# A change to a kernel

A Trainium2 kernel in raw Bass. Each change is traced through the code before it is run; then its result is given, and at the end why.

## The inputs

From the reference program:

~~~python
D_MODEL = 1024
BATCH = 1
SEQ = 512
DEPTH = 2
HEAD_DIM = 64
N_HEADS = D_MODEL // HEAD_DIM
N_MIXERS = 4
GROUP_HEADS = N_HEADS // N_MIXERS
GROUP_WIDTH = GROUP_HEADS * HEAD_DIM
D_FF = 4 * D_MODEL
NORM_EPS = 1e-6
Q_BLOCK = 128
NEG_INF = -1e30
FORCE = 1e30
TINY = 1e-30
N_BUCKETS = 32
MAX_DISTANCE = 128
N_BIAS_HEADS = 3 * GROUP_HEADS
MOBA_BLOCK = 256
MOBA_TOPK = 3
MOBA_Q_CHUNK = 64
NSA_KV_DIM = HEAD_DIM
CMP_LEN = 32
CMP_STRIDE = 16
CMP_HIDDEN = 256
SLC_LEN = 64
SLC_TOPN = 4
WINDOW = 512
DIFF_HALF = HEAD_DIM // 2
SPLIT_SIZES = ((GROUP_WIDTH,) * 3
               + (GROUP_WIDTH,) * 3
               + (GROUP_WIDTH,)
               + (NSA_KV_DIM,) * 6
               + (3 * GROUP_HEADS,)
               + (GROUP_WIDTH,) * 3)
D_IN = sum(SPLIT_SIZES)
D_FF_2 = 2816
D_POOL = 256
POOL_WINDOWS = (2, 4, 8, 16)
POOL_GROUP = D_POOL // len(POOL_WINDOWS)
D_CONV = 256
CONV_WIDTH = 3
NA_HEADS = 8
NA_HEAD_DIM = 64
D_NA = NA_HEADS * NA_HEAD_DIM
def setup_inputs(seed=0):
    out = dict(first_inputs(seed))
    for name, value in second_inputs(seed + 1).items():
        if name != "x":
            out[name + "_2"] = value
    return out
def setup_inputs(seed=0):
    import zlib
    import numpy as np
    out = dict(_drawn_inputs(seed))
    spreads = {}
    factors = {'cmp_pos_k': 23.094,
     'cmp_pos_v': 3.044,
     'diff_lambda': 15.2,
     'pool_scale_2': 3.249,
     'rpb_2': 64.0}
    for name, (base, spread) in spreads.items():
        noise = np.random.default_rng([zlib.crc32(name.encode()), seed]).standard_normal(out[name].shape)
        drawn = base * np.exp(spread * noise) if base else spread * noise
        out[name] = jnp.asarray(drawn.astype(out[name].dtype))
    for name, factor in factors.items():
        out[name] = (out[name] * factor).astype(out[name].dtype)
    return out
~~~

## The kernel

This version passes the check below. Parts that the changes do not touch are left out, as marked.

~~~python
import math
from collections import namedtuple
from contextlib import ExitStack
import numpy as np
import concourse.bass as bass
from concourse import mybir
ALU = mybir.AluOpType
ACT = mybir.ActivationFunctionType
AX = mybir.AxisListType
F32 = mybir.dt.float32
F32R = mybir.dt.float32r
P = 128
DEPTH = 2
SEQ = 512
D_MODEL = 1024
NT = SEQ // P
NC = D_MODEL // P
HEAD = 64
# ... lines 19 to 33 left out
DIFF_HALF = HEAD // 2
# ... lines 35 to 55 left out
SLOTS = 4
BLOCKS_AT = 12 * SEQ
PIECE = NC * P
# ... lines 59 to 72 left out
GP_SETUP = NC // 2
# ... lines 74 to 77 left out
GP_NA = GP_FFN
# ... lines 79 to 99 left out
STATS = 8
# ... lines 101 to 165 left out
def emit(nc, x_in, weights, const_in, bucket_in, par1_in, par2_in, table_in, rpb_in, out):
    with ExitStack() as ctx:
        def sb(name, shape, dtype=F32):
            return ctx.enter_context(nc.sbuf_tensor(name, shape, dtype))
        def sem(name):
            return ctx.enter_context(nc.semaphore(name))
        bias_rows = nc.dram_tensor("bias_rows", (12, SEQ + P), F32, kind="Internal").ap()
        bias_scratch = nc.dram_tensor("bias_scratch", (12, P, SEQ + P), F32, kind="Internal").ap()
        xT = sb("xT", [P, NC, SEQ])
# ... lines 175 to 177 left out
        opH = sb("opH", [P, NC, SEQ], F32R)
        opL = sb("opL", [P, NC, SEQ], F32R)
        wraw = sb("wraw", [P, SLOTS, PIECE])
        wH = sb("wH", [P, SLOTS, PIECE], F32R)
# ... lines 182 to 188 left out
        with ExitStack() as blocks_ctx:
            blocks_ctx.enter_context(nc.sbuf_tensor("below_blocks", [P, BLOCKS_AT], F32))
            blk = blocks_ctx.enter_context(nc.sbuf_tensor("blk", [P, CMP_LEN, 2 * HEAD], F32R))
            blkH, blkL = blk[:, :, 0:HEAD], blk[:, :, HEAD:2 * HEAD]
        with ExitStack() as scaled_ctx:
            scaled_ctx.enter_context(nc.sbuf_tensor("below_scaled", [P, 16 * SEQ], F32))
            scaledL = scaled_ctx.enter_context(nc.sbuf_tensor("scaledL", [P, NC, SEQ], F32R))
        big = sb("big", [P, 32 * SEQ])
        rows = sb("rows", [P, 2, SEQ])
# ... lines 198 to 202 left out
        with ExitStack() as centre_ctx:
            centre = centre_ctx.enter_context(nc.sbuf_tensor("centre", [P, SEQ], F32R))
# ... lines 205 to 211 left out
        ident, ones = c("ident"), c("ones")
# ... lines 213 to 275 left out
        chunk_squares = space[:, 28:30, :]
        stat = rows[:, 1, :]
        square_sum, variance = space[:, 30, :], space[:, 31, :]
# ... lines 279 to 293 left out
        eps_norm, eps_ln, one_col = bit(1), bit(1), bit(1)
# ... lines 295 to 302 left out
        def bank(name):
            return ctx.enter_context(nc.psum_tensor(name, [P, SEQ], F32))
        acc = [bank("acc0"), bank("acc1")]
        scp = [bank("score0"), bank("score1")]
        trp = [bank("trans0"), bank("trans1")]
        outp, spare = bank("outp"), bank("spare")
        w_loaded = [sem(f"w_loaded{s}") for s in range(SLOTS)]
        pieces_done, half_streamed = sem("pieces_done"), sem("half_streamed")
        evacuated = [sem("evacuated0"), sem("evacuated1")]
        const_rest = sem("const_rest")
        const_loaded, table_loaded = sem("const_loaded"), sem("table_loaded")
        x_loaded = [sem(f"x_loaded{t}") for t in range(NT)]
        par_loaded, rpb_loaded = sem("par_loaded"), sem("rpb_loaded")
        split_done, high_done = sem("split_done"), sem("high_done")
        op_raw, op_hi, op_lo = sem("op_raw"), sem("op_hi"), sem("op_lo")
# ... lines 318 to 325 stand in the diff
        pe_end, act_end, dve_end, pool_end = sem("pe_end"), sem("act_end"), sem("dve_end"), sem("pool_end")
        x_turned, vec_ready, vec_copied, tab_set = (sem("x_turned"), sem("vec_ready"), sem("vec_copied"),
                                                            sem("tab_set"))
        scaled_hi, scaled_lo, out_done = sem("scaled_hi"), sem("scaled_lo"), sem("out_done")
        squared, summed, rstd_ready = sem("squared"), sem("summed"), sem("rstd_ready")
        chunk_squared, square_added = sem("chunk_squared"), sem("square_added")
        stat_ready, ln_stat_ready = sem("stat_ready"), sem("ln_stat_ready")
        ln_summed, ln_squared, ln_var, ln_rstd, ln_scaled = (
            sem("ln_summed"), sem("ln_squared"), sem("ln_var"), sem("ln_rstd"), sem("ln_scaled"))
# ... lines 335 to 337 left out
        bias_loaded = [None if a is None else sem(f"bias_loaded{n}") for n, a in enumerate(stage_bias)]
# ... lines 339 to 361 left out
        def settle(eng, *waits):
            waits = [(s, eng.compute_val(value)) for s, value in waits]
            eng.wait_ge(const_loaded, 16)
            for s, value in waits:
                eng.wait_ge(s, value)
        def begin(eng, stage):
            settle(eng, *[(end, stage) for end in (pe_end, act_end, dve_end, pool_end)])
        def finish(eng, end):
            eng.drain().then_inc(end, 1)
        out_banks = [acc + trp, [spare, outp, scp[1], scp[0]]]
        def out_rows(half, t):
            return big[:, (2 * t + half) * SEQ:(2 * t + half + 1) * SEQ]
        def x_bank(t, half):
# ... lines 375 to 380 stand in the diff
            return bank[:, :].rearrange("p (k s) -> p k s", k=SLOTS)
        @block.sync
        def _(sp):
            first = CONST["neg_rows"][1]
            sp.dma_start(const[:, 0:first], const_in[:, 0:first]).then_inc(const_loaded, 16)
            def piece(offset, width, slot, split):
                if split is not None:
                    sp.wait_ge(split_done, split)
# ... lines 389 to 391 left out
            for t in range(NT):
                if t < SLOTS - 1:
                    piece(t * size, PIECE, t, None)
                sp.dma_start(big[:, t * D_MODEL:(t + 1) * D_MODEL], x_in[t * P:(t + 1) * P, :]).then_inc(x_loaded[t], 16)
# ... lines 396 to 402 left out
            for n in range(SLOTS, 6 * SLOTS):
# ... lines 404 to 407 left out
                elif n >= 2 * SLOTS and n % 2 == 0:
# ... lines 409 to 413 left out
            for n, r_gu in zip(PARTS2, R_GU):
# ... lines 415 to 429 left out
            for half, t, copied in [(0, t, (out_copied[0], t + 1)) for t in range(NT)] + [
# ... lines 431 to 433 left out
                cols = slice(half * SEQ, (half + 1) * SEQ)
                sp.dma_start(out[t * P:(t + 1) * P, cols], out_rows(half, t)).then_inc(stored, 16)
            sp.wait_ge(stored, 2 * NT * 16)
        @block.tensor
        def _(pe):
            def product(slot, rnd, accum, n=NC, hi=opH, lo=opL, ready=None):
                pe.wait_ge(split_done, rnd * SLOTS + slot + 1)
# ... lines 441 to 447 left out
                mm.then_inc(pieces_done, 1)
            def group(j, rnd, gp, n=NC, hi=opH, lo=opL, ready=None):
                pe.wait_ge(evacuated[j % 2], gp + j // 2)
                product(j, rnd, acc[j % 2], n, hi, lo, ready)
            def four(rnd, gp, n=NC, hi=opH, lo=opL, ready=None):
                for j in range(SLOTS):
                    group(j, rnd, gp, n, hi, lo, ready if j == 0 else None)
# ... lines 455 to 458 left out
            def first_groups(n, rnd, gp, banks, folded=None):
                for j in range(2):
                    pe.wait_ge(evacuated[j], gp)
                pe.wait_ge(split_done, rnd * SLOTS + len(banks))
                for k in range(NC):
                    pe.wait_ge(op_hi, n * NC + (k + 1))
                    w = slice(k * P, (k + 1) * P)
                    for j, bank in enumerate(banks):
                        pe.matmul(bank[:, :], wH[:, j, w], opH[:, k, :], start=k == 0, stop=False)
                        if j != folded:
                            pe.matmul(bank[:, :], wL[:, j, w], opH[:, k, :], start=False, stop=False)
                for j, bank in enumerate(banks):
                    for k in range(NC):
                        pe.wait_ge(op_lo, n * NC + (k + 1))
                        mm = pe.matmul(bank[:, :], wH[:, j, k * P:(k + 1) * P], opL[:, k, :],
                                       start=False, stop=k == NC - 1)
                    mm.then_inc(pieces_done, 1)
            def centred_group(d, rounds, gp, n, hi, lo, m):
                rnd, slot, accum = rounds + d // SLOTS, d % SLOTS, acc[d % 2][:, :]
                pe.wait_ge(evacuated[d % 2], gp + d // 2)
                pe.wait_ge(split_done, rnd * SLOTS + (slot + 1))
                for k in range(n):
                    w = slice(k * P, (k + 1) * P)
                    pe.matmul(accum, wH[:, slot, w], hi[:, k, :], start=k == 0, stop=False)
                    pe.matmul(accum, wH[:, slot, w], lo[:, k, :], start=False, stop=False)
                    pe.matmul(accum, wL[:, slot, w], hi[:, k, :], start=False, stop=False)
                    if d == 2 and k == n - 4:
                        pe.wait_ge(evacuated[0], gp + 1)
                        pe.matmul(scp[0][:, :], ones, xT[:, 0, :], start=True, stop=True).then_inc(centre_summed, 1)
                if d == 2:
                    pe.wait_ge(centre_ready, m + 1)
                    pe.matmul(scp[1][:, :], share[:, :], centre[:, :], start=True, stop=True
                              ).then_inc(centre_out, 1)
                pe.matmul(accum, share[:, :], centre[:, :], start=False, stop=True).then_inc(pieces_done, 1)
# ... lines 493 to 499 stand in the diff
                keep_warm(rnd, 3)
                pe.wait_ge(last_squared, last)
                pe.matmul(scp[0][:, :], ones, last_square, start=False, stop=True).then_inc(summed, 1)
                keep_warm(rnd, 13)
                finish(pe, pe_end)
# ... lines 505 to 515 stand in the diff
                    pass
            def half_of(a, hh):
                return a[HEAD * hh:HEAD * (hh + 1)]
            def q_tile(hh, t, q=qT):
                return half_of(q, hh)[:, t * P:(t + 1) * P]
            def v_head(hh, v=v_nat):
                return lambda j: v[:, j, HEAD * hh:HEAD * (hh + 1)]
            def three(accum, slot, w, k, first, last, hi=opH, lo=opL):
                pe.matmul(accum, wH[:, slot, w], hi[:, k, :], start=first, stop=False)
                pe.matmul(accum, wH[:, slot, w], lo[:, k, :], start=False, stop=False)
                return pe.matmul(accum, wL[:, slot, w], hi[:, k, :], start=False, stop=last)
            def attention(layer):
                at = layer * MAPS1
                done, gp = layer * (ROUNDS1 * SLOTS), layer * GPS1 + GP_SETUP
                def open_piece(name):
                    m = A_BANK[name]
                    pe.wait_ge(evacuated[m % 2], gp + m // 2)
                    pe.wait_ge(split_done, done + (A_AT[name] + 1))
                    return A_AT[name] % SLOTS, acc[m % 2][:, :]
                def piece(name, cuts=(2, 5, NC - 1)):
                    slot, to = open_piece(name)
                    order = MIX_ORDER if name == STREAM[-1] else range(NC)
                    for n, k in enumerate(order):
                        mm = three(to, slot, slice(k * P, (k + 1) * P), k, n == 0, n == NC - 1)
                        if n == NC - 1:
                            mm.then_inc(pieces_done, 1)
                        elif name == STREAM[-1] and n == OUT_A - 1:
# ... lines 543 to 548 left out
                def landed(name):
                    m = A_BANK[name]
                    pe.wait_ge(evacuated[m % 2], gp + (m // 2 + 1))
# ... lines 552 to 559 left out
                def compress(n):
                    slot = A_AT[f"C{n}"] % SLOTS
                    pe.wait_ge(split_done, done + (A_AT[f"C{n}"] + 1))
# ... lines 563 to 568 left out
                    mm.then_inc(pieces_done, 1)
# ... lines 570 to 695 left out
                def out_group(d, order, first_block, first_piece, m):
                    pe.wait_ge(evacuated[m % 2], gp + m // 2)
                    for n, k in enumerate(order):
                        block = first_block + n
                        index = R_ATT * SLOTS + first_piece + block // NC
                        if block % NC == 0 or n == 0:
                            pe.wait_ge(split_done, done + (index + 1))
# ... lines 703 to 706 left out
                        if block % NC == NC - 1:
                            mm.then_inc(pieces_done, 1)
# ... lines 709 to 743 left out
            def na_piece(layer, n):
                pe.wait_ge(evacuated[n % 2], layer * GPS2 + (GP_B2 + GP_NA + n // 2))
                pe.wait_ge(split_done, layer * (ROUNDS2 * SLOTS) + ((ROUND_B2 + ROUND_NA) * SLOTS + n + 1))
                slot, accum = n % SLOTS, acc[n % 2][:, :]
                for k in range(NC):
# ... lines 749 to 752 left out
                    if k == NC - 1:
                        mm.then_inc(pieces_done, 1)
# ... lines 755 to 761 left out
            def neighbourhood(layer):
# ... lines 763 to 765 left out
                gp = layer * GPS2 + (GP_B2 + GP_NA)
                def scores(u):
# ... lines 768 to 770 left out
                    if t == 0:
                        for name in (f"q{pair}", f"k{pair}"):
                            pe.wait_ge(evacuated[NA_AT[name] % 2], gp + (NA_AT[name] // 2 + 1))
# ... lines 774 to 842 left out
            def turn_x(t):
                pe.wait_ge(x_loaded[t], 16)
                for k in range(NC):
                    half = k // SLOTS
                    if t >= 2 and k % SLOTS == 0:
                        pe.wait_ge(evacuated[half], t - 1)
# ... lines 849 to 876 left out
            for layer in range(DEPTH):
# ... lines 878 to 882 left out
                pe.matmul(scp[0][:, :], ones, stat, start=True, stop=True).then_inc(summed, 1)
# ... lines 884 to 909 left out
            for k in range(NC):
                half = k // SLOTS
                pe.wait_ge(out_ready, max(k + 1, half * (SLOTS + 2)))
                for t in range(NT):
                    mm = pe.transpose(out_banks[half][t][:, k % SLOTS * P:(k % SLOTS + 1) * P],
                                      xT[:, k, t * P:(t + 1) * P], ident)
# ... lines 916 to 918 left out
        def _(act):
            def copy(to, src, scale=1.0):
                return act.activation(to, src, ACT.Copy, scale=scale)
            def power(rs, src, scale, eps, n_ready):
                act.activation(rs, src, ACT.Ln, scale=scale, bias=eps)
                act.drain()
                act.activation(rs, rs, ACT.Exp, scale=-0.5).then_inc(n_ready, 1)
            def op_high(src, k, n=None):
                if n is not None:
                    act.wait_ge(op_raw, n * NC + k + 1)
                copy(opH[:, k, :], src[:, k, :]).then_inc(op_hi, 1)
            def norm(n):
                act.wait_ge(summed, n + 1)
                power(rows[:, 0, :], scp[0][:, :], 1.0 / D_MODEL, eps_norm, rstd_ready)
# ... lines 933 to 935 left out
            def centred_squares(m, gp, rounds):
                def next_high(d):
                    rnd, slot = rounds + d // SLOTS, d % SLOTS
                    act.wait_ge(w_loaded[slot], rnd * 16 + 32)
                    act.wait_ge(pieces_done, rnd * SLOTS + (slot + 1))
                    copy(wH[:, slot, :], wraw[:, slot, :]).then_inc(next_rounded, 1)
                next_high(0)
                next_high(1)
                act.wait_ge(centre_summed, m + 1)
                copy(centre[:, :], scp[0][:, :], -1.0 / P).then_inc(centre_ready, 1)
                next_high(2)
                for k in range(NC):
                    if 3 <= k < NC - 1:
# ... lines 949 to 971 stand in the diff
                finish(act, act_end)
            def load_t5(to, head, heads, loaded):
                act.dma_start(to, bass.AP(bias_scratch.tensor, head * (P * (SEQ + P)) + (P - 1),
                                          [[SEQ + P - 1, P], [P * (SEQ + P), heads], [1, SEQ]])
                              ).then_inc(loaded, 16)
            def load_stage_bias(stage):
                first = {0: HEADS, 4: 2 * HEADS, 6: 0}[stage // 2 * 2]
                load_t5(stage_bias[stage], first + stage % 2 * 2, 2, bias_loaded[stage])
            def attention(layer):
                at = layer * MAPS1
                done = layer * (ROUNDS1 * SLOTS)
                def high_for(n):
                    slot = n % SLOTS
                    settle(act, (w_loaded[slot], layer * (ROUNDS1 * 16) + (n // SLOTS * 16 + 32)),
                           (pieces_done, done + (n + 1)))
                    copy(wH[:, slot, :], wraw[:, slot, :]).then_inc(high_done, 1)
                def out_of(name):
                    m = A_BANK[name]
                    act.wait_ge(pieces_done, done + (A_AT[name] + 1))
                    scale = 1.0
                    if name[0] == "v":
                        to = vT
                    elif name[0] in "qk":
                        core = int(name[1])
                        to = cores[core]["qk".index(name[0])]
                        if name[0] == "q":
                            scale = (DIFF_HALF if core in (2, 3) else HEAD) ** -0.5
                    elif name[0] == "p":
                        to, scale = side[:, 4 + int(name[1]), :], HEAD ** -0.5
                    else:
                        to = side[:, "cswg".index(name), :]
                    src = trp[m % 2] if name in "wg" else acc[m % 2]
                    copy(to, src[:, :], scale).then_inc(evacuated[m % 2], 1)
                    if name[0] == "v":
                        act.drain().then_inc(v_ready, 1)
                def values_by_key(core):
                    act.wait_ge(v_turned, layer * 6 + (core + 1))
                    copy(flat2(cores[core][2]), spare[:, :]).then_inc(v_copied, 1)
# ... lines 1010 to 1021 left out
                act.activation(gates, outp[:, :].rearrange("p (t g) -> p t g", t=NT)[:, :, 0:12], ACT.Exp,
                               scale=-1.0).then_inc(gate_exp, 1)
# ... lines 1024 to 1030 left out
                act.wait_ge(pieces_done, done + (A_AT["C7"] + 1))
                copy(rows[:, 1, 0:CMP_HIDDEN], scp[0][:, 0:CMP_HIDDEN]).then_inc(hid_out, 1)
# ... lines 1033 to 1040 left out
                act.activation(gt[:, :, 0:N_CMP], gx[:, :, 0:N_CMP], ACT.Square).then_inc(hid_sq, 1)
                act.wait_ge(hid_poly, layer + 1)
                act.activation(gt[:, :, 0:N_CMP], gt[:, :, 0:N_CMP], ACT.Exp,
                               scale=-2.0 * math.sqrt(2.0 / math.pi)).then_inc(hid_exp, 1)
# ... lines 1045 to 1071 left out
                def exponential(u):
                    x, pb = UNITS[u], 2 * SLOT_OF[u]
                    width = tiles_of(x)
                    if x.kind == "stick":
# ... lines 1076 to 1083 left out
                        act.activation(t, t, ACT.Ln, bias=one_col).then_inc(exped, 2)
# ... lines 1085 to 1104 left out
                def mix_high(n):
# ... lines 1106 to 1108 left out
                    elif n == OUT_A:
                        act.wait_ge(pieces_done, done + R_ATT * SLOTS)
# ... lines 1111 to 1114 left out
                    copy(opH[:, k, :], mixT[:, k, :]).then_inc(mix_hi, 1)
                for i in range(N_STEPS):
# ... lines 1117 to 1137 left out
                    for pair in range(PAIRS):
                        if i == LAST[4 + pair] + 4:
                            act.wait_ge(stage_read, layer * STAGES_A + (5 + pair))
                            act.activation(rows[:, 0, :], mixT[:, 6 + pair, :], ACT.Square).then_inc(df_sq, 1)
# ... lines 1142 to 1166 left out
            def neighbourhood(layer):
                mb = layer * (2 * NA_UNITS) + DEPTH * MAPS1
                tb = layer * (2 * NA_UNITS) + DEPTH * TRS1
                def out_of(n):
                    name = NA_ORDER[n]
                    act.wait_ge(pieces_done, layer * (ROUNDS2 * SLOTS) + ((ROUND_B2 + ROUND_NA) * SLOTS + n + 1))
                    q, kk, _ = na_qkv(int(name[1]))
                    src, done = (outp if n == 2 else acc[n % 2])[:, :], evacuated[n % 2]
                    by_row = src.rearrange("p (r c) -> p r c", r=GRID_H)
                    if name[0] == "q":
                        copy(q.rearrange("p (t r c) -> p r t c", r=GRID_H, t=NT),
                             src.rearrange("p (r t c) -> p r t c", r=GRID_H, t=NT), HEAD ** -0.5).then_inc(done, 1)
                    elif name[0] == "k":
                        copy(kk.rearrange("p (c r) -> p r c", r=GRID_H), by_row).then_inc(done, 1)
                    elif name[0] == "v":
                        copy(vT.rearrange("p (c r) -> p r c", r=GRID_H), by_row).then_inc(done, 1)
                        act.drain().then_inc(v_ready, 1)
                    else:
                        copy(side[:, int(name[1]), :], src).then_inc(done, 1)
                def values_by_key(pair):
                    act.wait_ge(v_turned, layer * NA_PAIRS + (DEPTH * 6 + pair + 1))
                    copy(flat2(na_qkv(pair)[2]), spare[:, :]).then_inc(v_copied, 1)
                def exponential(u):
                    width = NA_KEYS[u % NT]
                    for hh in range(2):
# ... lines 1192 to 1195 left out
                        act.activation(prob[:, m % 4, 0:width], score[:, hh, 0:width], ACT.Exp,
                                       bias=negmax[:, m % STATS:m % STATS + 1], scale=-1.0,
# ... lines 1198 to 1222 left out
            def ffn(stage, rounds, count, m, at, which):
                def gate(r, j, src):
                    settle(act, (pieces_done, r * SLOTS + rounds * SLOTS + 2 * j + 1),
                           *[(evacuated[1], r * 2 + count)][j:])
                    act.activation(evac[:, j, :], src[:, :], ACT.Silu).then_inc(evacuated[0], 1)
# ... lines 1228 to 1250 left out
            for t in range(NT):
                act.wait_ge(x_turned, 2 * t + 1)
                act.activation(x_part(squares, t, 0), by_chunk(x_bank(t, 0)), ACT.Square).then_inc(squared, 1)
                copy(x_part(xT, t, 0), by_chunk(x_bank(t, 0))).then_inc(evacuated[0], 1)
                settle(act, (evacuated[1], t + 1))
                act.activation(x_part(squares, t, 1), x_part(xT, t, 1), ACT.Square).then_inc(squared, 1)
# ... lines 1257 to 1264 left out
            for layer in range(DEPTH):
# ... lines 1266 to 1273 left out
                with act.Fori(0, PARTS1) as part:
                    gps = layer * GPS1 + part * GP_PART1 + (GP_SETUP + GP_MLP)
                    for j in range(PART):
                        settle(act, (evacuated[j % 2], gps + (j // 2 + 1)))
                        act.activation(hidH[:, j, :], evac[:, j % 2, :], ACT.Square).then_inc(relu_ready, 1)
                settle(act, (evacuated[1], layer * GPS1 + (GPS1 + GP_SETUP)))
                act.activation(last_square, xT[:, NC - 1, :], ACT.Square).then_inc(last_squared, 1)
# ... lines 1281 to 1309 left out
        def _(dve):
            def split(rnd, slot):
                dve.wait_ge(w_loaded[slot], rnd * 16 + 32)
                dve.wait_ge(pieces_done, rnd * SLOTS + slot + 1)
                split_piece(slot)
            def split_piece(slot):
                dve.tensor_copy(wH[:, slot, :], wraw[:, slot, :])
                low_part(slot)
            def low_part(slot):
                dve.drain()
                dve.tensor_tensor(wL[:, slot, :], wraw[:, slot, :], wH[:, slot, :].bitcast(F32), ALU.subtract
                                  ).then_inc(split_done, 1)
            def low_parts(src, n):
                for k in range(NC):
                    settle(dve, (op_hi, n * NC + k + 1))
                    dve.tensor_tensor(opL[:, k, :], src[:, k, :], opH[:, k, :].bitcast(F32), ALU.subtract
                                      ).then_inc(op_lo, 1)
            def norm(n, gain, to, at):
                dve.wait_ge(rstd_ready, n + 1)
                for k in range(NC):
                    dve.scalar_tensor_tensor(to[:, k, :], xT[:, k, :], gain[:, k:k + 1], rows[:, 0, :],
                                             ALU.mult, ALU.mult).then_inc(op_raw, 1)
                low_parts(to, at)
            def add_centred(rounds, m, scale):
                def next_low(d):
# ... lines 1335 to 1343 stand in the diff
                        dve.wait_ge(centre_out, m + 1)
                        for k in range(2):
# ... lines 1346 to 1385 stand in the diff
                            dve.wait_ge(out_turned, half * NT + t + 1)
                            dve.tensor_copy(out_rows(half, t), out_banks[half][t][:, :]).then_inc(out_copied[half], 1)
                    return
                for k in range(NC):
                    settle(dve, (op_hi, at * NC + k + 1))
                    dve.scalar_tensor_tensor(opL[:, k, :], xT[:, k, :], biases[k], opH[:, k, :].bitcast(F32),
                                             ALU.add, ALU.subtract).then_inc(op_lo, 1)
            def t5_cols(a, hh, t):
# ... lines 1394 to 1397 left out
            def attention(layer):
                at = layer * MAPS1
                gp = layer * GPS1 + GP_SETUP
                def split_for(n):
                    slot = n % SLOTS
                    dve.wait_ge(high_done, layer * ((R_ATT + R_OUT) * SLOTS) + (n + 1))
                    dve.tensor_tensor(wL[:, slot, :], wraw[:, slot, :], wH[:, slot, :].bitcast(F32), ALU.subtract
                                      ).then_inc(split_done, 1)
                def build_blocks():
                    settle(dve, (evacuated[0], gp + 1))
                    src = side[:, 0, :]
                    dve.tensor_tensor(blocks[:, :, 0:N_CMP],
                                      bass.AP(src.tensor, src.offset, [list(src.ap[0]), [1, CMP_LEN], [CMP_STRIDE, N_CMP]]),
                                      p1("pos").unsqueeze(2).to_broadcast([P, CMP_LEN, N_CMP]), ALU.add)
# ... lines 1412 to 1414 left out
                    diagonal = [(slice(HEAD * kv, HEAD * (kv + 1)), slice(CMP_PAD * kv, CMP_PAD * kv + N_CMP))
# ... lines 1416 to 1420 left out
                    for p, n in diagonal:
                        dve.tensor_tensor(blkL[p, 0:CMP_LEN, n], blocks[p, :, 0:N_CMP],
                                          blkH[p, 0:CMP_LEN, n].bitcast(F32), ALU.subtract)
# ... lines 1424 to 1476 left out
                dve.tensor_tensor(flat(pcg), flat(pcg), spread(cmax), ALU.subtract).then_inc(cmp_shift, 1)
# ... lines 1478 to 1516 left out
                def add_bias(u):
                    x = UNITS[u]
                    width = tiles_of(x)
                    for b in range(2):
                        m = (2 * u + b) % STATS
                        waits = [(scores_ready, at + (2 * u + b + 1))]
                        if x.kind == "stick":
                            if HELD_BY[u] is not None:
                                waits.append((transposed, at + 2 * (HELD_BY[u] + 1)))
                            settle(dve, *waits)
                            dve.tensor_tensor(logits_of(u)[:, b, 0:width], scp[b][:, 0:width],
                                              c("strict")[:, SEQ - width:SEQ], ALU.add).then_inc(biased, 1)
                            continue
                        if x.kind == "nsa" and x.part == 0:
                            waits.append((sel_ready, layer * (2 * PAIRS * NT) + (2 * (x.pair * NT + x.t) + b + 1)))
                            bias = sel_bias[:, b, 0:width]
                        else:
                            bias = t5_cols(stage_bias[x.stage], x.part if x.kind == "diff" else b, x.t)
# ... lines 1535 to 1538 left out
                        settle(dve, *waits)
                        dve.tensor_tensor_reduce(ring[:, 2 * SLOT_OF[u] + b, 0:width], scp[b][:, 0:width], bias, -1.0, 3e38,
                                                 ALU.add, ALU.min, negmax[:, m:m + 1]).then_inc(biased, 1)
                def weigh(u):
# ... lines 1543 to 1545 left out
                    if x.kind == "stick":
# ... lines 1547 to 1555 left out
                        dve.tensor_tensor(z, t, z, ALU.add).then_inc(sb_arg, 1)
# ... lines 1557 to 1610 left out
                def add_group(group):
# ... lines 1612 to 1614 left out
                    else:
                        dve.wait_ge(pieces_done, layer * (ROUNDS1 * SLOTS) + R_ATT * SLOTS + (group // 2 + 1))
                    dve.tensor_tensor(xT[:, d, :], acc[m % 2][:, :], xT[:, d, :], ALU.add).then_inc(evacuated[m % 2], 1)
# ... lines 1618 to 1669 left out
            def neighbourhood(layer):
                mb = layer * (2 * NA_UNITS) + DEPTH * MAPS1
                tb = layer * (2 * NA_UNITS) + DEPTH * TRS1
                gp = layer * GPS2 + (GP_B2 + GP_NA)
                def split_for(n):
                    split(layer * ROUNDS2 + (ROUND_B2 + ROUND_NA + n // SLOTS), n % SLOTS)
                def landed(name):
                    n = NA_AT[name]
                    dve.wait_ge(evacuated[n % 2], gp + (n // 2 + 1))
                def add_bias(u):
# ... lines 1680 to 1682 left out
                    bias = (first_bias, inner_bias, last_bias)[part]
                    for hh in range(2):
# ... lines 1685 to 1690 left out
                        settle(dve, *waits)
# ... lines 1692 to 1745 left out
            def add_tile(rounds, r, j, scale):
                dve.wait_ge(pieces_done, r * SLOTS + rounds * SLOTS + j + 1)
                tile = r * SLOTS + j
                x = xT[:, tile, :] if isinstance(tile, int) else xT[:, bass.ds(tile, 1), :].rearrange("p a s -> p (a s)")
                if scale is None:
                    ins = dve.tensor_tensor(x, acc[j % 2][:, :], x, ALU.add)
                else:
                    ins = dve.scalar_tensor_tensor(x, x, scale, acc[j % 2][:, :], ALU.mult, ALU.add)
                ins.then_inc(evacuated[j % 2], 1)
# ... lines 1755 to 1766 left out
            def ffn(stage, rounds, silu, m, which, at, par_at=None):
                def hidden(r, j, src):
                    split(r + rounds, 2 * j)
                    dve.wait_ge(silu_ready, silu + r * 2 + j + 1)
                    dve.wait_ge(pieces_done, r * SLOTS + rounds * SLOTS + 2 * j + 2)
                    dve.scalar_tensor_tensor(raw[:, j, :], src[:, :], 0.5, evac[:, j, :], ALU.mult,
                                             ALU.mult).then_inc(evacuated[1], 1)
# ... lines 1774 to 1804 left out
            for t in range(NT):
# ... lines 1806 to 1809 left out
                dve.tensor_copy(x_part(xT, t, 1), by_chunk(x_bank(t, 1))).then_inc(evacuated[1], 1)
# ... lines 1811 to 1813 left out
            for layer in range(DEPTH):
# ... lines 1815 to 1825 left out
                with dve.Fori(0, PARTS1) as part:
                    rounds = layer * ROUNDS1 + part * R_PART1 + ROUND_MLP
                    tiles = layer * (PARTS1 * PART) + part * PART
                    for j in range(PART):
                        waits = [(pieces_done, rounds * SLOTS + (j + 1)), (rstd_ready, layer * 2 + 2)]
                        if j >= 2:
                            waits.append((relu_ready, tiles + (j - 1)))
                        settle(dve, *waits)
                        dve.scalar_tensor_tensor(evac[:, j % 2, :], acc[j % 2][:, :], 0.0, rows[:, 0, :],
                                                 ALU.max, ALU.mult).then_inc(evacuated[j % 2], 1)
# ... lines 1836 to 1862 left out
        def _(pool):
# ... lines 1864 to 1883 left out
            def window_means(i):
# ... lines 1885 to 1893 left out
                at, done = 0, 0
# ... lines 1895 to 1911 left out
            for layer in range(DEPTH):
# ... lines 1913 to 1923 left out
                for u, x in enumerate(UNITS):
# ... lines 1925 to 1928 left out
                    for hh in range(2):
# ... lines 1930 to 1934 left out
                        settle(pool, *waits)
                        pool.tensor_tensor(
# ... lines 1937 to 1939 left out
                            ALU.add).then_inc(sel_ready, 1)
                gps = layer * GPS1 + GP_SETUP
                for k in range(1, NC):
                    settle(pool, (chunk_squared, layer * NC + (k + 1)))
                    pool.tensor_tensor(stat, stat, chunk_squares[:, k % 2, :], ALU.add).then_inc(square_added, 1)
# ... lines 1945 to 1951 left out
            for layer in range(DEPTH):
# ... lines 1953 to 1958 left out
                gp = layer * GPS2 + (GP_B2 + GP_NA)
# ... lines 1960 to 2018 left out
def _pieces(inputs):
# ... lines 2020 to 2026 left out
    for l in range(DEPTH):
        w = g["w_in"][l]
        def cols(i, pair):
# ... lines 2030 to 2032 left out
        both = np.concatenate([g[n][l].reshape(CMP_LEN, HEAD, CMP_HIDDEN).transpose(1, 0, 2)
                               for n in ("cmp_k_w1", "cmp_v_w1")], 0)
# ... lines 2035 to 2137 left out
~~~

## The check

Each version is built for the chip and then run in the instruction-level simulator with its race detector on. The run must end, and the outputs must be finite and agree with the reference within bounds. A version can fail by a data race, a semaphore race, a deadlock, NaN or inf, wrong values, a read of memory that it has not written, or a refusal by the build. The simulator fills memory that was never written with NaN and refuses most reads of bytes that still belong to an earlier tile.

## Change 1, to the kernel above

~~~diff
--- before.py
+++ after.py
@@ -318,8 +318,8 @@
         last_squared, next_rounded = sem("last_squared"), sem("next_rounded")
         centre_summed, centre_ready, centre_out, first_centred = (
             sem("centre_summed"), sem("centre_ready"), sem("centre_out"), sem("first_centred"))
-        squares_added, ln_total, mean_squared, var_ready = (
-            sem("squares_added"), sem("ln_total"), sem("mean_squared"), sem("var_ready"))
+        squares_added, half_added, tail_squared, mean_squared, var_ready = (
+            sem("squares_added"), sem("half_added"), sem("tail_squared"), sem("mean_squared"), sem("var_ready"))
         hid_ready, relu_ready = sem("hid_ready"), sem("relu_ready")
         bias_stored = [sem(f"bias_stored{n}") for n in range(3)]
         rows_stored, t5_loaded, stored = sem("rows_stored"), sem("t5_loaded"), sem("stored")
@@ -375,6 +375,8 @@
             return (acc, trp)[t % 2][half]
         def x_part(a, t, half):
             return a[:, half * SLOTS:(half + 1) * SLOTS, t * P:(t + 1) * P]
+        halves = (slice(0, SEQ // 2), slice(SEQ // 2, SEQ))
+        var_banks = (scp[1], spare)
         def by_key(bank, n):
             return bank[:, 0:n * P].rearrange("p (j s) -> p j s", s=P)
         def by_chunk(bank):
@@ -493,7 +495,7 @@
             def keep_warm(rnd, count):
                 pe.wait_ge(split_done, rnd * SLOTS + 1)
                 for _ in range(count):
-                    pe.matmul(spare[:, :], wH[:, 0, 0:P], wH[:, 0, 0:SEQ], start=True, stop=True)
+                    pe.matmul(outp[:, :], wH[:, 0, 0:P], wH[:, 0, 0:SEQ], start=True, stop=True)
             def norm(n, last, rnd):
                 settle(pe, (stat_ready, n))
                 pe.matmul(scp[0][:, :], ones, stat, start=True, stop=False)
@@ -505,11 +507,18 @@
             def layer_norm(m, rnd, gp):
                 settle(pe, (ln_stat_ready, m + 1))
                 pe.matmul(scp[0][:, :], ones, stat, start=True, stop=False)
-                settle(pe, (evacuated[1], gp + NC // 2))
-                pe.matmul(scp[0][:, :], ones, xT[:, NC - 1, :], start=False, stop=True).then_inc(ln_summed, 1)
-                settle(pe, (ln_total, m + 1))
-                pe.matmul(scp[1][:, :], ones, square_sum, start=True, stop=True).then_inc(ln_var, 1)
-                keep_warm(rnd, 13)
+                pe.wait_ge(squares_added, (m + 1) * (NC - 1))
+                for half, bank in zip(halves, var_banks):
+                    pe.matmul(bank[:, half], ones, square_sum[:, half], start=True, stop=False)
+                for half, added in zip(halves, ((half_added, m + 1), (evacuated[1], gp + NC // 2))):
+                    settle(pe, added)
+                    mm = pe.matmul(scp[0][:, half], ones, xT[:, NC - 1, half], start=False, stop=half is halves[1])
+                mm.then_inc(ln_summed, 1)
+                for n, (half, bank) in enumerate(zip(halves, var_banks)):
+                    pe.wait_ge(tail_squared, 2 * m + (n + 1))
+                    pe.matmul(bank[:, half], ones, chunk_squares[:, (NC - 1) % 2, half], start=False, stop=True
+                              ).then_inc(ln_var, 1)
+                keep_warm(rnd, 7)
                 finish(pe, pe_end)
             def rest_of(fill):
                 for _ in fill:
@@ -949,23 +958,36 @@
                         next_high(k)
                     if k < 2:
                         act.wait_ge(first_centred, m + 1)
+                    elif k == NC - 1:
+                        act.wait_ge(squares_added, m * (NC - 1) + (k - 1))
+                        for half, added in zip(halves, ((half_added, m + 1), (evacuated[1], gp + NC // 2))):
+                            settle(act, added)
+                            act.activation(chunk_squares[:, k % 2, half], xT[:, k, half], ACT.Square
+                                           ).then_inc(tail_squared, 1)
+                        break
                     else:
                         settle(act, (evacuated[k % 2], gp + (k // 2 + 1)), (squares_added, m * (NC - 1) + (k - 1)))
                     act.activation(chunk_squares[:, k % 2, :], xT[:, k, :], ACT.Square).then_inc(ln_squared, 1)
             def layer_norm(m, at, which):
                 act.wait_ge(ln_summed, m + 1)
-                act.activation(variance, scp[0][:, :], ACT.Square, scale=1.0 / D_MODEL).then_inc(mean_squared, 1)
-                act.wait_ge(var_ready, m + 1)
-                power(rows[:, 0, :], variance, 1.0, eps_ln, ln_rstd)
+                for half in halves:
+                    act.activation(variance[:, half], scp[0][:, half], ACT.Square, scale=1.0 / D_MODEL
+                                   ).then_inc(mean_squared, 1)
+                for n, half in enumerate(halves):
+                    act.wait_ge(var_ready, 2 * m + (n + 1))
+                    power(rows[:, 0, half], variance[:, half], 1.0, eps_ln, ln_rstd)
                 biases = [p2("ln_b")[:, which * NC + k:which * NC + k + 1] for k in range(NC)]
                 if m == 3 * DEPTH - 1:
                     for k in range(NC):
-                        act.wait_ge(ln_scaled, m * NC + k + 1)
+                        act.wait_ge(ln_scaled, m * (NC + 1) + (k + 2))
                         act.activation(xT[:, k, :], xT[:, k, :], ACT.Identity, bias=biases[k]).then_inc(out_ready, 1)
                     return
+                act.wait_ge(ln_scaled, m * (NC + 1) + 1)
+                act.activation(opH[:, 0, halves[0]], xT[:, 0, halves[0]], ACT.Identity, bias=biases[0])
                 for k in range(NC):
-                    act.wait_ge(ln_scaled, m * NC + k + 1)
-                    act.activation(opH[:, k, :], xT[:, k, :], ACT.Identity, bias=biases[k]).then_inc(op_hi, 1)
+                    act.wait_ge(ln_scaled, m * (NC + 1) + (k + 2))
+                    cols = halves[1] if k == 0 else slice(0, SEQ)
+                    act.activation(opH[:, k, cols], xT[:, k, cols], ACT.Identity, bias=biases[k]).then_inc(op_hi, 1)
                 for k in range(NC):
                     act.wait_ge(op_lo, at * NC + k + 1)
                     act.activation(xT[:, k, :], xT[:, k, :], ACT.Identity, bias=biases[k])
@@ -1335,9 +1357,23 @@
                     dve.wait_ge(next_rounded, m * (NC - 1) + (d + 1))
                     dve.tensor_tensor(wL[:, d % SLOTS, :], wraw[:, d % SLOTS, :], wH[:, d % SLOTS, :].bitcast(F32),
                                       ALU.subtract).then_inc(split_done, 1)
+                def add_last():
+                    dve.wait_ge(pieces_done, rounds * SLOTS + NC)
+                    for half, added in zip(halves, (half_added, evacuated[1])):
+                        x, out_sum = xT[:, NC - 1, half], acc[(NC - 1) % 2][:, half]
+                        if scale is None:
+                            ins = dve.tensor_tensor(x, out_sum, x, ALU.add)
+                        else:
+                            ins = dve.scalar_tensor_tensor(x, x, scale, out_sum, ALU.mult, ALU.add)
+                        ins.then_inc(added, 1)
                 for d in range(NC):
+                    if d == NC - 1:
+                        next_low(NC - 2)
                     if d >= 3:
                         add_square(m, d - 1)
+                    if d == NC - 1:
+                        add_last()
+                        break
                     add_tile(rounds, d // SLOTS, d % SLOTS, scale)
                     if d == 2:
                         dve.drain()
@@ -1346,40 +1382,41 @@
                             ins = dve.tensor_tensor(xT[:, k, :], scp[1][:, :], xT[:, k, :], ALU.add)
                         ins.then_inc(first_centred, 1)
                         next_low(2)
-                        dve.wait_ge(ln_squared, m * NC + 2)
+                        dve.wait_ge(ln_squared, m * (NC - 1) + 2)
                         dve.tensor_tensor(square_sum, chunk_squares[:, 0, :], chunk_squares[:, 1, :], ALU.add
                                           ).then_inc(squares_added, 2)
                     if d < NC - 2 and d != 2:
                         next_low(d)
-                add_square(m, NC - 1, ln_total)
-                next_low(NC - 2)
-            def add_square(m, k, done=None):
+            def add_square(m, k):
                 dve.drain()
-                dve.wait_ge(ln_squared, m * NC + (k + 1))
+                dve.wait_ge(ln_squared, m * (NC - 1) + (k + 1))
                 dve.tensor_tensor(square_sum, square_sum, chunk_squares[:, k % 2, :], ALU.add
-                                  ).then_inc(done or squares_added, 1)
+                                  ).then_inc(squares_added, 1)
             def layer_norm(m, which, at):
                 gains = [p2("ln_g")[:, which * NC + k:which * NC + k + 1] for k in range(NC)]
                 biases = [p2("ln_b")[:, which * NC + k:which * NC + k + 1] for k in range(NC)]
                 def centre(k):
                     dve.scalar_tensor_tensor(xT[:, k, :], scp[0][:, :], -1.0 / D_MODEL, xT[:, k, :], ALU.mult, ALU.add)
-                def scale(k):
-                    dve.scalar_tensor_tensor(xT[:, k, :], xT[:, k, :], gains[k], rows[:, 0, :], ALU.mult, ALU.mult
+                def scale(k, cols):
+                    dve.scalar_tensor_tensor(xT[:, k, cols], xT[:, k, cols], gains[k], rows[:, 0, cols], ALU.mult, ALU.mult
                                              ).then_inc(ln_scaled, 1)
-                dve.wait_ge(mean_squared, m + 1)
-                dve.wait_ge(ln_var, m + 1)
-                dve.scalar_tensor_tensor(variance, scp[1][:, :], 1.0 / D_MODEL, variance, ALU.mult, ALU.subtract
-                                         ).then_inc(var_ready, 1)
-                ahead = 3 if m == 3 * DEPTH - 1 else 2
+                for n, (half, bank) in enumerate(zip(halves, var_banks)):
+                    dve.wait_ge(mean_squared, 2 * m + (n + 1))
+                    dve.wait_ge(ln_var, 2 * m + (n + 1))
+                    dve.scalar_tensor_tensor(variance[:, half], bank[:, half], 1.0 / D_MODEL, variance[:, half],
+                                             ALU.mult, ALU.subtract).then_inc(var_ready, 1)
+                ahead = 3 if m == 3 * DEPTH - 1 else 1
                 for k in range(ahead):
                     centre(k)
                 dve.drain()
-                dve.wait_ge(ln_rstd, m + 1)
-                for k in range(NC):
-                    scale(k)
-                    if k + ahead < NC:
-                        centre(k + ahead)
+                for n, half in enumerate(halves):
+                    dve.wait_ge(ln_rstd, 2 * m + (n + 1))
+                    scale(0, half)
+                for k in range(1, NC):
+                    if k + ahead - 1 < NC:
+                        centre(k + ahead - 1)
                         dve.drain()
+                    scale(k, slice(0, SEQ))
                 if m == 3 * DEPTH - 1:
                     for half in range(2):
                         for t in range(NT if half == 0 else 2):
~~~

### Trace

1. The diff, in order.
   - Semaphores: `ln_total` goes; `half_added` and `tail_squared` arrive.
   - `halves` = columns 0:256 and 256:512; `var_banks` = `scp[1]`, `spare`.
   - `keep_warm` writes `outp` instead of `spare`.
   - PE `layer_norm`: sums in halves, chunk 7's squares added by PE, 7 warm matmuls instead of 13.
   - ACT `centred_squares`: chunk 7 squared in halves, counted on `tail_squared`.
   - ACT `layer_norm`: `variance`, `rows[:, 0]` and `opH` chunk 0 by halves; new `ln_scaled` targets.
   - DVE `add_centred`: `next_low(6)` earlier, `add_last` added, the chunk 7 square sum removed.
   - DVE `layer_norm`: variance and scale of chunk 0 by halves; `ahead` 2 becomes 1.

2. Do the square counts agree? ACT increments `ln_squared` for k=0..6, which is 7 per m, and breaks at k=7. DVE waits `m * (NC - 1) + 2`, then `m * (NC - 1) + (k + 1)` for k=2..6. For m=0 these are 2, 3, 4, 5, 6, 7; for m=5 the last is 42, which equals 6*7. `squares_added` gets 2, then one each for k=2..6, again 7. PE waits `(m + 1) * (NC - 1)`, so 7 at m=0 and 42 at m=5. The totals agree.

3. Can ACT overwrite `chunk_squares[:, 1]` while it is in use at k=7? It waits `squares_added` for 7m+6. That value is reached by `add_square(m, 5)`, the last reader of slot 1. Slot 0, holding square 6, is not touched. PE then reads slot 1 by half after `tail_squared` 2m+1 and 2m+2. The next m's write at k=1 follows `centre_summed`, which a later PE matmul raises, and the skill page on TensorE says matmuls complete in program order. Ordered.

4. Does moving `next_low(NC - 2)` ahead of `add_square(6)` and the last tile close a cycle? It waits `next_rounded` 7m+7, raised by ACT's `next_high(6)`. That call waits for `w_loaded[2]` and `pieces_done` of group 6. On ACT it stands before square 6. The old `add_tile` for tile 7 stood after `add_square(6)`, which needed square 6, so the old code already required `next_high(6)` before tile 7. PE group 7 needs the split made by `next_low(3)`, not this one. No new dependency is added. `wL` slot 2 is overwritten only after group 6, since ACT's wait covers it.

5. `add_last`, m=0. DVE waits `pieces_done` at `rounds * SLOTS + 8`, adds columns 0:256 and raises `half_added` to 1, then adds 256:512 and raises `evacuated[1]`. One increment of `evacuated[1]` remains for tile 7, so gp+4 still holds. PE and ACT each read a half after its own semaphore. `acc[7 % 2]` is `acc[1]`, correct for group 7. The in-place halves are disjoint.

6. Could PE and DVE wait on each other? PE, after group 7, waits `ln_stat_ready`, then `squares_added` 7, then `half_added`. DVE reaches 7 at `add_square(6)`, which needs only ACT's square 6, behind tile 6. Then `add_last` needs group 7, already issued. ACT's k=7 branch needs 6 adds and the half. PE's matmuls on chunk 7's squares need only ACT. The Pool lines that make `stat` are left out; nothing in the diff removes an increment they are shown to need.

7. PSUM accumulation. In `scp[0]`, the `stat` matmul starts the whole bank, setting the bits on all 512 columns. The two half matmuls have `start=False`, so each adds. `stop=half is halves[1]` is False then True, since `zip` hands over the same slice objects. Is the left half read unclosed? The Trainium skill's PSUM page says `last_mm` behaves as no flag, and the last matmul of the bank carries the stop. The variance halves start in two different banks, so neither `start=True` clears the other's bits; each is completed by one `start=False` matmul over the same columns.

8. Bank conflicts. DVE reads `scp[1]` half 0 after `ln_var` 2m+1 while PE may write `spare` half 1: different banks. ACT reads `scp[0]` for the squared mean. DVE's `centre(0)` also reads `scp[0]`, but only after the loop has waited `mean_squared` 2m+2, so both ACT reads are over. The earlier DVE read of `scp[1]` at d=2 precedes `squares_added`. That also protects PE's new start in `scp[1]`.

9. Is `outp` free for `keep_warm`? Its printed readers before the final `out_banks` use are the `gates` exponential in attention and `out_of(2)` in the neighbourhood stage. Both feed stages whose results must exist before the next norm's sums. Later writers are on PE itself. The final `out_banks` use of `outp` and `spare` waits `out_ready`, after DVE has consumed the variance. `spare` was already a scratch target here, and is now written a little earlier.

10. ACT and DVE statistics. ACT raises `mean_squared` to 2m+1 and 2m+2; DVE raises `var_ready` alike; `power` raises `ln_rstd` alike. Each waiter uses 2m+n+1. At m=5 they are 11 and 12. `rows[:, 0, half]` for the second half is written while DVE scales with the first: disjoint columns. `power` keeps its `drain` between Ln and Exp.

11. Scale schedule. `ahead` = 1: `centre(0)`, drain, two halves of `scale(0)`; then for k=1..7 `centre(k)`, drain, `scale(k)`. With `ahead` = 3: centres 0, 1, 2 first; k=1 gives centre 3, and k=5 gives centre 7. k=6 and k=7 add none. Every chunk is centred once, with a drain before its scale. `ln_scaled` rises 2+7=9 per m; ACT waits 9m+1, then 9m+k+2, ending at 9m+9. At m=5, k=0 waits 47, which means both halves.

12. Is the first half of `opH` chunk 0 published? Its ACT instruction has no increment; the second half's carries `op_hi`. The skill page says ScalarE's queue is strict FIFO, and the increment sits on a later engine instruction of the same kind. DVE's two centring adds already publish both tiles by the last one's increment. `op_hi` stays at 8 per norm.

13. Build points. Operands remain F32 in SBUF for `ones`, `square_sum` and `chunk_squares`; the matmuls shrink to 256 columns. The semaphore total grows by one net; the complete count is not printed. No printed line still names `ln_total`.

14. Forecast: no fault follows from the printed lines. The riskiest new access is PE's read of chunk 7's squares beside ACT writing the other half, closed by `pe.wait_ge(tail_squared, 2 * m + (n + 1))`. Next is the uncounted `opH` half, ordered by ACT's queue. The version should pass.

Verdict before the run: it passes the check (chance of passing: 84 in 100).

### Result

The version passed the check. It also gave the right result on a Trainium2 chip.

## Why change 1 passed

A near version failed with a data race:

~~~text
PsumBankConflict: PSUM bank conflict (core 0): PE WRITE(score0) and the earlier DVE READ(score0) both use PSUM bank 2, partitions 0-31, and nothing orders them: the earlier instruction is DVE instruction #3138 and engine PE is only synchronized with DVE instructions through #3135.
Prior Instruction I-22369 : DVE TensorScalarPtr out=[dt.float32@xT_set+3584:[[4096, 128], [1, 512]]] in=[dt.float32@score0_set:[[512, 128], [1, 512]], -0.0009765625, dt.float32@xT_set+3584:[[4096, 128], [1, 512]]] op0=AluOpType.mult reverse0=False op1=AluOpType.add reverse1=False apply_transpose=False is_tensor_scalar_addr=False is_scalar_tensor_tensor=True is_tensor_tensor_scan=False negate_second_output=False 
[cut]
~~~

From that version to this one:

~~~diff
--- before.py
+++ after.py
@@ -1406,5 +1406,7 @@
                     dve.scalar_tensor_tensor(variance[:, half], bank[:, half], 1.0 / D_MODEL, variance[:, half],
                                              ALU.mult, ALU.subtract).then_inc(var_ready, 1)
-                centre(0)
+                ahead = 3 if m == 3 * DEPTH - 1 else 1
+                for k in range(ahead):
+                    centre(k)
                 dve.drain()
                 for n, half in enumerate(halves):
@@ -1412,6 +1414,7 @@
                     scale(0, half)
                 for k in range(1, NC):
-                    centre(k)
-                    dve.drain()
+                    if k + ahead - 1 < NC:
+                        centre(k + ahead - 1)
+                        dve.drain()
                     scale(k, slice(0, SEQ))
                 if m == 3 * DEPTH - 1:
~~~

In every norm but the last, the change moves each `centre(k)` next to its scale; the near version did so in the last norm too. `centre` reads `scp[0]`. After the last norm (m=5), `out_banks[1][3]` is `scp[0]`. PE's transposes of chunks 4 to 7 into the half-1 banks first wait `max(k + 1, half * (SLOTS + 2))`, which is 6 at k=4. ACT raises `out_ready` to 6 after chunk 5, having waited `ln_scaled` 45+7=52, the increment of `scale(5)`.

With `ahead = 3 if m == 3 * DEPTH - 1 else 1`, trip k=5 issues `centre(7)`, a drain, then `scale(5)`. PE's wait thus covers the last read of `scp[0]`.

The near version issued `centre(7)` after `scale(6)`, behind the signal PE waits for. Its message fits: the DVE read has output `xT_set+3584`, which is 7*512, chunk 7, with scale -1/1024, and reads `score0`. PE was synchronized only through #3135, the read is #3138. The two versions differ only at m=5, after which the printed PE writes to `scp[0]` are the half-1 transposes. Likely #3135 is `scale(5)`; the message as shown prints no PE instruction.

The rule is the message's: one PSUM bank, the same partitions, nothing ordering PE and DVE. The Trainium skill's PSUM page states the hazard per bank and quadrant. The near version on a chip: not run.

The trace in hindsight. Step 11 comes nearest to the deciding fact: it finds centre 7 at k=5 for `ahead` = 3, but uses it only for coverage and drains. Step 8 stops at `centre(0)`, and step 9 names "`outp` and `spare`" among the final banks without following `scp[0]`, so PE's wait for 6 was never set against `centre(7)`. Step 14's riskiest access, the halves of chunk 7, is closed but is not where the near version broke. Steps 6 and 9 rest partly on left-out lines (the makers of the norm's `stat`, other users of `outp` and `spare`); the pass settles those doubts for the simulator, and the chip run gave a right result.

To carry over. When a change moves reads of a PSUM bank later among an engine's instructions, find that bank's next writer, including its reuse under another list such as `out_banks`, and check that the increment it waits for comes after the last moved read.
